# A change to a kernel

A Trainium2 kernel in raw Bass. Each change is traced through the code before it is run; then its result is given, and at the end why.

## The inputs

From the reference program:

~~~python
D_MODEL = 1024
BATCH = 1
SEQ = 512
DEPTH = 1
POOL_WINDOWS = (2, 4, 8, 16)
POOL_GROUPS = 4
POOL_GROUP_W = 128
POOL_W = POOL_GROUPS * POOL_GROUP_W
GLA_HEADS = 4
GLA_DK = 64
GLA_DV = 128
GLA_KEY = GLA_HEADS * GLA_DK
GLA_VAL = GLA_HEADS * GLA_DV
GATE_RANK = 16
GATE_NORMALIZER = 16.0
CHUNK = 64
MIX_W = POOL_W + GLA_VAL
IN_COLS = POOL_W + 2 * GLA_KEY + GLA_VAL + GATE_RANK + GLA_VAL
IN_SPLITS = (POOL_W,
             POOL_W + GLA_KEY,
             POOL_W + 2 * GLA_KEY,
             POOL_W + 2 * GLA_KEY + GLA_VAL,
             POOL_W + 2 * GLA_KEY + GLA_VAL + GATE_RANK)
MEM_LEN = 256
XATTN_HEADS = 4
XATTN_HD = D_MODEL // XATTN_HEADS
N_EXPERTS = 32
TOP_K = 4
D_FF = D_MODEL
SWIGLU_LIMIT = 7.0
SWIGLU_ALPHA = 1.702
MOE_BLOCK = 128
EPS = 1e-6
kernel_name = 'hybrid_pool_gla_xattn_moe_block'
_drawn_inputs = setup_inputs
def setup_inputs(seed: int = 0) -> dict:
    key = jax.random.key(seed)
    ks = jax.random.split(key, 24)
    L = DEPTH
    def nrm(k, shape, scale):
        return jax.random.normal(k, shape, jnp.float32) * scale
    return {
        'x': nrm(ks[0], (BATCH, SEQ, D_MODEL), 1.0),
        'mem': nrm(ks[1], (BATCH, MEM_LEN, D_MODEL), 1.0),
        'norm_mix_g': 1.0 + nrm(ks[2], (L, D_MODEL), 0.05),
        'w_in': nrm(ks[3], (L, D_MODEL, IN_COLS), D_MODEL ** -0.5),
        'w_pool': nrm(ks[4], (L, POOL_GROUPS, POOL_GROUP_W, POOL_GROUP_W), POOL_GROUP_W ** -0.5),
        'pool_scale': 1.0 + nrm(ks[5], (L, POOL_W), 0.1),
        'w_gate_up': nrm(ks[6], (L, GATE_RANK, GLA_KEY), GATE_RANK ** -0.5),
        'b_gate_up': nrm(ks[7], (L, GLA_KEY), 0.1),
        'gla_norm_g': 1.0 + nrm(ks[8], (L, GLA_DV), 0.05),
        'w_out': nrm(ks[9], (L, MIX_W, D_MODEL), MIX_W ** -0.5),
        'norm_xattn_g': 1.0 + nrm(ks[10], (L, D_MODEL), 0.05),
        'norm_mem_g': 1.0 + nrm(ks[11], (L, D_MODEL), 0.05),
        'w_xq': nrm(ks[12], (L, D_MODEL, D_MODEL), D_MODEL ** -0.5),
        'w_xk': nrm(ks[13], (L, D_MODEL, D_MODEL), D_MODEL ** -0.5),
        'w_xv': nrm(ks[14], (L, D_MODEL, D_MODEL), D_MODEL ** -0.5),
        'w_xo': nrm(ks[15], (L, D_MODEL, D_MODEL), D_MODEL ** -0.5),
        'norm_moe_g': 1.0 + nrm(ks[16], (L, D_MODEL), 0.05),
        'w_router': nrm(ks[17], (L, D_MODEL, N_EXPERTS), D_MODEL ** -0.5),
        'b_router': nrm(ks[18], (L, N_EXPERTS), 0.01),
        'w_gu': nrm(ks[19], (L, N_EXPERTS, D_MODEL, 2 * D_FF), D_MODEL ** -0.5),
        'b_gu': nrm(ks[20], (L, N_EXPERTS, 2 * D_FF), 0.01),
        'w_dn': nrm(ks[21], (L, N_EXPERTS, D_FF, D_MODEL), D_FF ** -0.5),
        'b_dn': nrm(ks[22], (L, N_EXPERTS, D_MODEL), 0.01),
        'norm_final_g': 1.0 + nrm(ks[23], (D_MODEL,), 0.05),
    }
def setup_inputs(seed=0):
    import zlib
    import numpy as np
    out = dict(_drawn_inputs(seed))
    spreads = {}
    factors = {'norm_xattn_g': 3.564, 'b_gu': 8.0, 'b_dn': 8.0}
    for name, (base, spread) in spreads.items():
        noise = np.random.default_rng([zlib.crc32(name.encode()), seed]).standard_normal(out[name].shape)
        drawn = base * np.exp(spread * noise) if base else spread * noise
        out[name] = jnp.asarray(drawn.astype(out[name].dtype))
    for name, factor in factors.items():
        out[name] = (out[name] * factor).astype(out[name].dtype)
    return out
~~~

## The kernel

This version passes the check below. Parts that the changes do not touch are left out, as marked.

~~~python
from contextlib import ExitStack
import concourse.bass as bass
from concourse import mybir
F32 = mybir.dt.float32
BF16 = mybir.dt.bfloat16
I32 = mybir.dt.int32
U32 = mybir.dt.uint32
ALU = mybir.AluOpType
ACT = mybir.ActivationFunctionType
AX = mybir.AxisListType
P = 128
EPS = 1e-6
# ... lines 13 to 15 left out
SWIGLU_LIMIT = 7.0
SWIGLU_ALPHA = 1.702
CHUNK = 64
SUB = 32
NSUB = P // SUB
NCOL = P // SUB
# ... lines 22 to 58 left out
def decoder_layer(nc, a, out):
    T, D = a["x"].shape[1:]
    M = a["mem"].shape[1]
    E = a["w_gu"].shape[1]
    F = a["w_dn"].shape[2]
    TT, KD, KF, MT = T // P, D // P, F // P, M // P
    TOPK = 4
    assert TT == NSUB
    MAX_EXTRA = T * TOPK // (P + 1)
    NBLK = E + MAX_EXTRA
    NB = NBLK + 1
    GK = 2
    NG = KD // GK
    FQ, DQ = F // NCOL, D // NCOL
    x_d = a["x"].rearrange("o (t p) d -> p (o t) d", p=P)
    mem_d = a["mem"].rearrange("o (t p) d -> p (o t) d", p=P)
    out_d = out.rearrange("o (t p) d -> p (o t) d", p=P)
    w_in_d = a["w_in"].rearrange("o (k p) n -> p (o k) n", p=P)
    wsq = {n: a[n].rearrange("o (k p) n -> p (o k) n", p=P) for n in ("w_out", "w_xq", "w_xk", "w_xv", "w_xo")}
    h3_d = nc.dram_tensor("h3_rows", (T, D), F32).ap()
    acc_d = nc.dram_tensor("acc_rows", (T * NCOL, DQ), F32).ap()
    acc_tok = acc_d.rearrange("(t p j) d -> p t (j d)", p=P, j=NCOL)
    h3_tok = h3_d.rearrange("(t p) d -> p t d", p=P)
    with ExitStack() as ctx:
        def sb(name, shape, dt=F32):
# ... lines 84 to 94 stand in the diff
        pool_s = sb("pool_s", [P, 2, PAD + T])
        gbc = sb("gbc", [P, D])
        ident = sb("ident", [P, P])
        ones = sb("ones", [P, P])
        causal = sb("causal", [P, P])
        before = sb("before", [P, P], BF16)
        ones_b = sb("ones_b", [P, P], BF16)
        w_pool = sb("w_pool_sb", [P, 4, P])
        w_gate = sb("w_gate_sb", [16, 256])
        w_rt = sb("w_router_sb", [P, KD, E])
        b_rt = sb("b_router_sb", [P, E])
        cols = sb("cols", [P, 8])
        stat = sb("stat", [P, 3, 24])
        inv_cnt = sb("inv_cnt", [P, PAD])
        eps_c = sb("eps_c", [P, 1])
# ... lines 110 to 116 stand in the diff
        assert w_in_cols == 2064
        R0, R1, R2 = W[:, 0:8192], W[:, 8192:16384], W[:, 16384:24576]
        w_u = R0[:, 0:4096].rearrange("p (k n) -> p k n", k=KD)
        w_qk = R0[:, 4096:8192].rearrange("p (k n) -> p k n", k=KD)
        w_v = R1[:, 0:4096].rearrange("p (k n) -> p k n", k=KD)
        w_r = R1[:, 4096:8192].rearrange("p (k n) -> p k n", k=KD)
        sq = [R[:, :].rearrange("p (k n) -> p k n", k=KD) for R in (R0, R1, R2)]
# ... lines 124 to 144 left out
        nrm_t = nrm[:, :].rearrange("p (t d) -> p t d", t=4)
# ... lines 146 to 177 left out
        meta = rt(3048, 8 * NB).rearrange("p (s c b) -> p s c b", s=4, c=2)
        ebc = rt(3432, NB)
        nsubf = rt(3480, NB)
        assert NB == 48 and 2 * F + D == 3072
        bias3 = KT[:, 0:6, :].rearrange("p k n -> p (k n)").bitcast(BF16)
        b_all = hflat[:, 0:3072]
        assert NB == 48 and 2 * F + D == 3072
        xg = nrm[:, 0:1024]
        a_sb = nrm[:, 1024:2048].rearrange("p (s n) -> p s n", s=4)
        y_sb = nrm[:, 2048:3072].rearrange("p (s n) -> p s n", s=4)
        up_sb = nrm[:, 3072:4096].rearrange("p (s n) -> p s n", s=4)
        xT = hflat[:, 0:1024].rearrange("p (k n) -> p k n", k=8)
        aT = hflat[:, 1024:2048].rearrange("p (s c n) -> p s c n", s=4, c=2)
# ... lines 191 to 197 stand in the diff
        x_in = [sem("x_in0"), sem("x_in1")]
        mem_in, small_in, g_in, consts = sem("mem_in"), sem("small_in"), sem("g_in"), sem("consts")
        w_landed = {n: sem(f"landed_{n}") for n in ("qk", "lr", "v", "u", "r", "w_xk", "w_xv", "w_out", "w_xq", "w_xo")}
        g_used = sem("g_used")
        sq_sum = sem("sq_sum")
        normed = sem("normed")
        gl = sem("gate_logs")
        gd = sem("gate_dve")
        kd_ready, pooled, states, osq_ready, mixed = sem("kd_ready"), sem("pooled"), sem("states"), sem("osq_ready"), sem("mixed")
        sig_ready = sem("sig_ready")
        maxed, exped, prob_ready = sem("maxed"), sem("exped"), sem("prob_ready")
        act_step, dve_step, pool_step = sem("act_step"), sem("dve_step"), sem("pool_step")
        h3_out = sem("h3_out")
        top_ready, gate_exp, mask_ready, vals_ready, vals_used = sem("top_ready"), sem("gate_exp"), sem("mask_ready"), sem("vals_ready"), sem("vals_used")
        ctl_ready = sem("ctl_ready")
        bias_in, bias_step = sem("bias_in"), sem("bias_step")
        gu_in = [sem(f"gu_in{g}") for g in range(NG)]
# ... lines 215 to 224 stand in the diff
            eng.wait_ge(bank_full[n % 8], n // 8 + 1)
            return PS[n % 8]
        def freed(job):
            return bank_free[JOB[job] % 8]
        def evacuated(eng, *job):
            n = JOB[job]
            eng.wait_ge(bank_free[n % 8], n // 8 + 1)
        NORMS = [("x", t) for t in range(TT)] + [("mem", t) for t in range(MT)] + [("x1", t) for t in range(TT)] + \
                [("x2", t) for t in range(TT)] + [("out", t) for t in range(TT)]
        NORM = {n: i for i, n in enumerate(NORMS)}
        G_LOADS = ["norm_mix_g", "norm_mem_g", "norm_xattn_g", "norm_moe_g", "norm_final_g"]
        @block.sync
        def _(sp):
            def load_g(i):
                if i:
                    sp.wait_ge(g_used, i)
                src = a[G_LOADS[i]]
                src = src if i < 4 else src.rearrange("(o d) -> o d", o=1)
                sp.dma_start(gbc[:, :], src.to_broadcast([P, D])).then_inc(g_in, 16)
            sp.dma_start(x_sb[:, 0:2, :], x_d[:, 0:2, :]).then_inc(x_in[0], 16)
            load_g(0)
            sp.dma_start(w_lr, w_in_d[:, :, 1536:1552], allow_slow_non_contiguous=True).then_inc(w_landed["lr"], 16)
            sp.dma_start(x_sb[:, 2:4, :], x_d[:, 2:4, :]).then_inc(x_in[1], 16)
            sp.dma_start(w_qk, w_in_d[:, :, 512:1024]).then_inc(w_landed["qk"], 16)
            sp.dma_start(w_v, w_in_d[:, :, 1024:1536]).then_inc(w_landed["v"], 16)
            sp.dma_start(w_u, w_in_d[:, :, 0:512]).then_inc(w_landed["u"], 16)
            sp.dma_start(w_r, w_in_d[:, :, 1552:2064]).then_inc(w_landed["r"], 16)
            for h in range(2):
                evacuated(sp, "xt", 3, h)
            sp.dma_start(V[:, :, :], mem_d).then_inc(mem_in, 16)
            load_g(1)
            full(sp, "u", 3)
            sp.dma_start(w_xk, wsq["w_xk"]).then_inc(w_landed["w_xk"], 16)
            full(sp, "r", 3)
            sp.dma_start(w_xv, wsq["w_xv"]).then_inc(w_landed["w_xv"], 16)
            load_g(2)
            full(sp, "K", 3)
            sp.dma_start(w_out, wsq["w_out"]).then_inc(w_landed["w_out"], 16)
            sp.wait_ge(mixed, 4)
            evacuated(sp, "pool", 3)
            full(sp, "o", 3)
            sp.dma_start(w_xq, wsq["w_xq"]).then_inc(w_landed["w_xq"], 16)
            load_g(3)
# ... lines 268 to 301 stand in the diff
            def step(ins):
                steps[0] += 1
                ins.then_inc(act_step, 1)
                act.wait_ge(act_step, steps[0])
            act.dma_start(cols[:, 0:4], a["pool_scale"].rearrange("o (g p) -> p (o g)", p=P),
                          allow_slow_non_contiguous=True).then_inc(small_in, 16)
# ... lines 308 to 314 left out
            act.dma_start(b_rt[:, :], a["b_router"].to_broadcast([P, E])).then_inc(small_in, 16)
            def squares(name, t, src, dst):
                n = NORM[name, t]
                step(act.activation(dst, src, ACT.Square, scale=float(D) ** -0.5, accum_out=stat[:, 0, n:n + 1]))
                act.activation(stat[:, 1, n:n + 1], stat[:, 0, n:n + 1], ACT.Sqrt, bias=eps_c[:, 0:1]).then_inc(sq_sum, 1)
            def copy_bank(job, dst, src=None, **kw):
                ps = full(act, *job)
                act.activation(dst, ps[:, :] if src is None else src(ps), ACT.Copy, **kw).then_inc(freed(job), 1)
# ... lines 323 to 341 left out
            for p in range(2):
                act.wait_ge(gd, 4 + p + 1)
                act.activation(qe[:, p, :], gc[:, p, :], ACT.Exp).then_inc(gl, 1)
                act.activation(ke[:, p, :], gc[:, p, :], ACT.Exp, scale=-1.0).then_inc(gl, 1)
                for c in range(8):
                    last = gc[:, p, c * CHUNK + CHUNK - 1:c * CHUNK + CHUNK]
                    act.activation(kd[:, p, c * CHUNK:(c + 1) * CHUNK], gc[:, p, c * CHUNK:(c + 1) * CHUNK], ACT.Exp,
                                   scale=-1.0, bias=last).then_inc(gl, 1)
# ... lines 350 to 357 left out
            for h in range(4):
# ... lines 359 to 361 left out
                act.activation(sig_r[:, h, :], mixT[:, 4 + h, :], ACT.Sigmoid).then_inc(sig_ready, 1)
            for g in range(4):
# ... lines 364 to 366 left out
                act.activation(mixT[:, g, :], ps[:, :], ACT.Copy, scale=cols[:, g:g + 1]).then_inc(freed(("pool", g)), 1)
            for c in range(4):
                copy_bank(("K", c), KT[:, 2 * c:2 * c + 2, :], lambda ps: ps[:, :].rearrange("p (a n) -> p a n", a=2))
            for h in range(4):
# ... lines 371 to 375 left out
                act.activation(pool_s[:, h % 2, 0:T], o_sb[:, h, :], ACT.Square).then_inc(osq_ready, 1)
# ... lines 377 to 409 left out
            for i, q in enumerate((slice(0, 128), slice(64, 128), slice(96, 128))):
                if i:
                    act.wait_ge(bias_step, 2 * i)
                act.activation(bias3[q, :], b_all[q, :], ACT.Copy).then_inc(bias_step, 1)
            for t in range(TT + 1):
                if t < TT:
# ... lines 416 to 420 left out
                                evacuated(act, "pt", h, m)
                    squares("x2", t, x_sb[:, t, :], nrm_t[:, t, :])
                if t:
                    copy_bank(("h3t", t - 1, 1), hT[:, 4:8, t * P - P:t * P], lambda ps: ps[:, :].rearrange("p (k n) -> p k n", k=4))
            for t in range(TT):
# ... lines 426 to 454 stand in the diff
                n = JOB[job]
                if n >= 8:
                    pe.wait_ge(bank_free[n % 8], n // 8)
                return PS[n % 8]
            def fills(job):
                return bank_full[JOB[job] % 8]
            def turn(job, src, width=P):
                ps = bank(*job)
                for i in range(4):
                    last = pe.transpose(ps[:, i * P:(i + 1) * P], src(i), ident[:, :])
# ... lines 465 to 471 left out
            for t in range(TT):
                pe.wait_ge(normed, NORM["x", t] + 1)
# ... lines 474 to 498 left out
            for t in range(2):
                pe.wait_ge(normed, NORM["mem", t] + 1)
# ... lines 501 to 510 left out
            for p in range(2):
                evacuated(pe, "kd", p)
                for c in range(2):
# ... lines 514 to 520 left out
                    last.then_inc(fills(("ds", p, c)), 1)
# ... lines 522 to 562 left out
            def residual_and_turn(product_name, turn_name, norm_name, w, behind=None):
                for t in range(TT + 1):
# ... lines 565 to 570 left out
                    if t:
                        pe.wait_ge(normed, NORM[norm_name, t - 1] + 1)
# ... lines 573 to 619 left out
            for t in range(TT + 1):
                for s in range(min(t + 1, TT)):
                    last = pe.matmul(ps[:, t * E:(t + 1) * E], before[:, :] if s == t else ones_b[:, :], maskb[:, s, :],
# ... lines 623 to 631 left out
            pe.wait_ge(vals_ready, 5)
            pe.wait_ge(consts, 6)
            ps = bank("meta")
            for s in range(4):
                last = pe.matmul(ps[:, s * 2 * NB:(s + 1) * 2 * NB], spread[:, s, :], tabv.rearrange("p c b -> p (c b)"),
                                 start=True, stop=True)
# ... lines 638 to 646 stand in the diff
            rows_turn(0)
            evacuated(pe, "meta")
            with pe.Fori(0, NBLK) as b:
                with pe.If(b < blocks):
# ... lines 651 to 657 stand in the diff
                                pe.matmul(ps, sel[:, :], bias3[:, 0:2 * F].rearrange("p (h n) -> p h n", h=2)[:, :, j * FQ:(j + 1) * FQ],
                                          start=True, stop=False)
                        for k in range(GK * g, GK * g + GK):
                            for j in range(NCOL):
# ... lines 662 to 669 stand in the diff
                                          bias3[:, 2 * F + j * DQ:2 * F + (j + 1) * DQ], start=True, stop=False)
                        for k in range(GK * g, GK * g + GK):
# ... lines 672 to 700 stand in the diff
            def step(ins):
                steps[0] += 1
                ins.then_inc(dve_step, 1)
                dve.wait_ge(dve_step, steps[0])
            def norm(name, t, src, g):
                n = NORM[name, t]
# ... lines 707 to 709 left out
                return dve.scalar_tensor_tensor(out=nrm_t[:, t, :], in0=src, scalar=stat[:, 2, n:n + 1], in1=gbc[:, :],
                                                op0=ALU.mult, op1=ALU.mult).then_inc(normed, 1)
            def copy_bank(job, dst, src=None):
                ps = full(dve, *job)
                dve.tensor_copy(dst, ps[:, :] if src is None else src(ps)).then_inc(freed(job), 1)
            def gains_used(n):
                dve.wait_ge(normed, n)
                dve.engine_nop().then_inc(g_used, 1)
# ... lines 718 to 729 left out
            dve.tensor_scalar(qg[:, 0, :], ps[:, :], float(CHUNK) ** -0.5, None, ALU.mult).then_inc(freed(("q", 0)), 1)
# ... lines 731 to 733 left out
            for p in range(2):
# ... lines 735 to 737 left out
                dve.scalar_tensor_tensor(out=gtmp[:, p, :], in0=gc[:, p, :], scalar=-1.0, in1=gc[:, p, :],
                                         op0=ALU.mult, op1=ALU.max).then_inc(gd, 1)
# ... lines 740 to 742 left out
                dve.engine_nop().then_inc(freed(("gate", p)), 1)
# ... lines 744 to 746 left out
            for p in range(2):
# ... lines 748 to 750 left out
                dve.tensor_tensor_scan(gc[:, p, :], keep, gtmp[:, p, :], 0.0, ALU.mult, ALU.add).then_inc(gd, 1)
            for p in range(2):
                base = 2 + 10 * p
                evacuated(dve, "q", p)
                evacuated(dve, "k", p)
                dve.wait_ge(gl, base + 10)
                for dst, src in ((qe, qg), (ke, kg), (kd, kg)):
# ... lines 758 to 760 left out
                    dve.tensor_tensor(dst[:, p, :], dst[:, p, :], src[:, p, :], ALU.mult).then_inc(kd_ready, 1)
# ... lines 762 to 784 left out
            for p in range(2):
                even, odd = full(dve, "ds", p, 0), full(dve, "ds", p, 1)
# ... lines 787 to 791 left out
                dve.engine_nop().then_inc(freed(("ds", p, 0)), 1)
                dve.engine_nop().then_inc(freed(("ds", p, 1)), 1)
                dve.engine_nop().then_inc(states, 1)
# ... lines 795 to 808 left out
            for h in range(4):
# ... lines 810 to 815 left out
                dve.tensor_tensor(mixT[:, 4 + h, :], sig_r[:, h, :], gc[:, 1, :], ALU.mult).then_inc(mixed, 1)
                dve.wait_ge(mixed, h + 1)
            def residual(job, t, n):
                ps = full(dve, *job)
                dve.tensor_tensor(x_sb[:, t, n * 512:(n + 1) * 512], x_sb[:, t, n * 512:(n + 1) * 512], ps[:, :],
                                  ALU.add).then_inc(freed(job), 1)
# ... lines 822 to 835 left out
            for h in range(4):
# ... lines 837 to 840 left out
                for t in range(4):
# ... lines 842 to 844 left out
                    dve.tensor_scalar(prob[:, h, t, :], prob[:, h, t, :], soft[:, 2, i:i + 1], None, ALU.mult).then_inc(prob_ready, 1)
                    if t % 2:
                        dve.engine_nop().then_inc(freed(("sc", h, t // 2)), 1)
# ... lines 848 to 850 left out
            def top_four(t):
                ps = full(dve, "lg", t)
                dve.wait_ge(consts, 5)
                dve.tensor_tensor(logits[:, t, :], ps[:, 0:E], b_rt[:, :], ALU.add).then_inc(freed(("lg", t)), 1)
                evacuated(dve, "lg", t)
                step(dve.max(top8[:, t, :], logits[:, t, :]))
                dve.tensor_scalar(gsum[:, t:t + 1], top8[:, t, 0:1], -1.0, None, ALU.mult).then_inc(top_ready, 1)
# ... lines 858 to 869 left out
            dve.tensor_tensor(maskb, prod[:, 0], prod[:, 1], ALU.add).then_inc(mask_ready, 1)
# ... lines 871 to 874 left out
            dve.tensor_copy(rank.rearrange("p t e -> p (t e)"), ps[:, 0:5 * E]).then_inc(freed(("rank",)), 1)
# ... lines 876 to 896 left out
            step(dve.tensor_tensor(vals4[:, :, :, 0, :], inblk, tokp.rearrange("p (k t b) -> p k t b", k=1, b=1).to_broadcast([P, 4, TT, NB]), ALU.mult))
            step(dve.tensor_tensor(vals4[:, :, :, 1, :], inblk,
                                   gate4.rearrange("p t (k b) -> p k t b", b=1).to_broadcast([P, 4, TT, NB]), ALU.mult))
# ... lines 900 to 902 left out
            step(dve.tensor_scalar(nsubf[:, 0:E], cnt, 0.0, None, ALU.is_gt))
            for i in range(1, NSUB):
                step(dve.scalar_tensor_tensor(out=nsubf[:, 0:E], in0=cnt, scalar=float(i * SUB), in1=nsubf[:, 0:E], op0=ALU.is_gt, op1=ALU.add))
            step(dve.memset(nsubf[:, E:NB], float(NSUB)))
            step(dve.tensor_copy(ebc[:, 0:E], iota_e[:, :]))
            xsum = inblk.rearrange("p k t b -> p (k t b)")[:, 0:(NB - E) * E].rearrange("p (i e) -> p i e", e=E)
            step(dve.tensor_tensor(xsum, xend.rearrange("p (i e) -> p i e", i=1).to_broadcast([P, NB - E, E]),
                                   iota_b[:, 0:NB - E].rearrange("p (i e) -> p i e", e=1).to_broadcast([P, NB - E, E]), ALU.is_le))
            step(dve.tensor_reduce(ebc[:, E:NB], xsum, AX.X, ALU.add))
# ... lines 912 to 917 stand in the diff
            dve.tensor_copy(tabv.rearrange("p c b -> p (c b)"), ps[:, 0:2 * NB]).then_inc(vals_ready, 1)
            dve.wait_ge(vals_ready, 5)
            dve.tensor_scalar(gidx, tabv[:, 0, :], -1.0, 0.0, ALU.add, ALU.max).then_inc(freed(("tab",)), 1)
            evacuated(dve, "tab")
            def pick_row(b):
                dve.tensor_scalar(cur_i[:, 0:1], gidx[:, bass.ds(b, 1)], 0.0, None, ALU.add).then_inc(row_picked, 1)
            def pick_bias(b):
                dve.tensor_scalar(sel[:, :], ebc[:, bass.ds(b, 1)].to_broadcast([P, SUB]), row_e[:, 0:1], None,
                                  ALU.is_equal).then_inc(sel_ready, 1)
            pick_row(0)
            pick_bias(0)
            ps = full(dve, "meta")
            dve.tensor_copy(meta.rearrange("p s c b -> p (s c b)"), ps[:, 0:8 * NB]).then_inc(freed(("meta",)), 1)
            evacuated(dve, "meta")
            row = meta[:, :, 0, :]
            empty = inblk.rearrange("p k t b -> p (k t) b")[:, 0:NSUB, :]
            step(dve.tensor_scalar(empty, row, 0.0, 16384.0, ALU.is_equal, ALU.mult))
# ... lines 935 to 976 stand in the diff
        def _(pool):
            steps = [0]
            def step(ins, s=pool_step):
                steps[0] += 1
                ins.then_inc(pool_step, 1)
                pool.wait_ge(pool_step, steps[0])
            step(pool.memset(ident[:, :], 0.0))
            pool.affine_select(out=ident[:, :], in_=ident[:, :], compare_op=ALU.not_equal, fill=1.0, base=0,
# ... lines 985 to 988 left out
            step(pool.memset(before[:, :], 1.0))
            pool.affine_select(out=before[:, :], in_=before[:, :], compare_op=ALU.is_gt, fill=0.0, base=0,
# ... lines 991 to 997 left out
            pool.nop().then_inc(consts, 1)
# ... lines 999 to 1010 left out
            pool.nop().then_inc(consts, 1)
# ... lines 1012 to 1015 left out
            for i in (0, 2, 3):
                q = slice(32 * i, 32 * i + 32)
                pool.dma_start(b_all[q, 0:2 * F], a["b_gu"][0]).then_inc(bias_in, 16)
                pool.dma_start(b_all[q, 2 * F:2 * F + D], a["b_dn"][0]).then_inc(bias_in, 16)
            for t in range(TT):
                pool.wait_ge(normed, NORM["x2", t] + 1)
                pool.dma_start(h3_tok[:, t, :], nrm_t[:, t, :]).then_inc(h3_out, 16)
                pool.dma_start(acc_tok[:, t, :], x_sb[:, t, :]).then_inc(added, 16)
            full(pool, "x2", 3, 1)
            step(pool.memset(spread.rearrange("p s q -> p (s q)"), 0.0))
            for s in range(NSUB):
                part = spread[:, s, :].rearrange("p (j r) -> p j r", j=4)
                step(pool.affine_select(out=part, in_=part, compare_op=ALU.not_equal, fill=1.0, base=-SUB * s,
                                        pattern=[[0, 4], [-1, SUB]], channel_multiplier=1))
            pool.nop().then_inc(consts, 1)
            pool.wait_ge(h3_out, 16 * TT)
            pool.wait_ge(added, 16 * TT)
            gathered_end, added_end = pool.alloc_register("gathered_end"), pool.alloc_register("added_end")
            pool.reg_mov(gathered_end, 16)
            pool.reg_mov(added_end, 16 * TT)
            def gather():
                pool.indirect_dma_start(xg, None, h3_d, bass.IndirectOffsetOnAxis(ap=cur_i[:, 0:1], axis=0)).then_inc(gathered, 16)
            pool.wait_ge(ctl_ready, 1)
            blocks = pool.value_load(ctl[0:1, 1, 63:64], min_val=E, max_val=NBLK)
            pool.wait_ge(row_picked, 1)
            gather()
# ... lines 1042 to 1056 stand in the diff
            pool.wait_ge(added, added_all)
            pool.tensor_tensor(pool_end[0:1, 1:2], eps_c[0:1, 0:1], eps_c[0:1, 0:1], ALU.add).then_inc(all_added, 1)
_INS = ["x", "mem", "norm_mix_g", "w_in", "w_pool", "pool_scale", "w_gate_up", "b_gate_up", "gla_norm_g", "w_out",
        "norm_xattn_g", "norm_mem_g", "w_xq", "w_xk", "w_xv", "w_xo", "norm_moe_g", "w_router", "b_router",
        "w_gu", "b_gu", "w_dn", "b_dn", "norm_final_g"]
def kernel(**inputs):
# ... lines 1063 to 1076 left out
~~~

## The check

Each version is built for the chip and then run in the instruction-level simulator with its race detector on. The run must end, and the outputs must be finite and agree with the reference within bounds. A version can fail by a data race, a semaphore race, a deadlock, NaN or inf, wrong values, a read of memory that it has not written, or a refusal by the build. The simulator fills memory that was never written with NaN and refuses most reads of bytes that still belong to an earlier tile.

## Change 1, to the kernel above

~~~diff
--- before.py
+++ after.py
@@ -84,11 +84,12 @@
             return ctx.enter_context(nc.sbuf_tensor(name, shape, dt))
         def sem(name):
             return ctx.enter_context(nc.semaphore(name))
-        W = sb("weights", [P, 3 * 8192])
-        x_sb = sb("x_sb", [P, TT, D])
+        big = sb("big", [P, 4 * 8192])
+        W = big[:, 0:3 * 8192]
+        x_sb = big[:, 3 * 8192:3 * 8192 + 4096].rearrange("p (t d) -> p t d", t=TT)
+        mixT = big[:, 3 * 8192 + 4096:4 * 8192].rearrange("p (k n) -> p k n", k=KD)
         nrm = sb("nrm", [P, 4096])
         hT = sb("hT", [P, KD, T])
-        mixT = sb("mixT", [P, KD, T])
         qreg = sb("qreg", [P, 4096])
         KT = sb("KT", [P, KD, M])
         V = sb("V", [P, MT, D])
@@ -110,7 +111,7 @@
         pool_end = sb("pool_end", [1, 2])
         soft = sb("soft", [P, 4, 16])
         sel = sb("sel", [P, SUB], BF16)
-        ctl = sb("ctl", [1, 2, 64], I32)
+        ctl = sb("ctl", [1, 3, 64], I32)
         cur_i = sb("cur_i", [P, 8], I32)
         cur_g = sb("cur_g", [P, 4])
         w_in_cols = a["w_in"].shape[2]
@@ -191,7 +192,7 @@
         gm_sb = hflat[:, 2048:3072].rearrange("p (s n) -> p s n", s=4)
         sg_sb = hflat[:, 3072:4096].rearrange("p (s n) -> p s n", s=4)
         wg = W[:, 0:16384].rearrange("p (k h n) -> p k h n", k=KD, h=2)
-        wd = W[:, 16384:24576].rearrange("p (k n) -> p k n", k=KF)
+        wd = big[:, 16384:32768].rearrange("p (a k n) -> p a k n", a=2, k=KF)
         PS = [ctx.enter_context(nc.psum_tensor(f"bank{i}", [P, 512], F32)) for i in range(8)]
         bank_full = [sem(f"bank_full{i}") for i in range(8)]
         bank_free = [sem(f"bank_free{i}") for i in range(8)]
@@ -215,10 +216,12 @@
         dn_in = [sem(f"dn_in{g}") for g in range(NG)]
         gu_used, dn_used = sem("gu_used"), sem("dn_used")
         row_picked, sel_ready, gathered, xt_full, xT_ready = sem("row_picked"), sem("sel_ready"), sem("gathered"), sem("xt_full"), sem("xT_ready")
-        gu_full, gate_min, sig_done, a_ready = sem("gu_full"), sem("gate_min"), sem("sig_done"), sem("a_ready")
-        at_full, aT_ready, dn_full, y_ready, added = sem("at_full"), sem("aT_ready"), sem("dn_full"), sem("y_ready"), sem("added")
+        others_done, gate_min, sig_done, a_ready = sem("others_done"), sem("gate_min"), sem("sig_done"), sem("a_ready")
+        at_full, aT_ready, y_ready, added = sem("at_full"), sem("aT_ready"), sem("y_ready"), sem("added")
+        block_added = sem("block_added")
         moe_step = sem("moe_step")
-        all_added, final_in, out_done = sem("all_added"), sem("final_in"), sem("out_done")
+        all_added, out_done = sem("all_added"), sem("out_done")
+        final_in = [sem(f"final_in{t}") for t in range(TT)]
         block = ctx.enter_context(nc.Block())
         def full(eng, *job):
             n = JOB[job]
@@ -268,34 +271,53 @@
             full(sp, "x1", 3, 1)
             sp.dma_start(w_xo, wsq["w_xo"]).then_inc(w_landed["w_xo"], 16)
             full(sp, "Q", 7)
+            def expert_rows(name, e, g):
+                return a[name][0, e].rearrange("(k p) n -> p k n", p=P)[:, GK * g:GK * g + GK, :]
+            def gate_up_tiles(g):
+                return wg[:, GK * g:GK * g + GK].rearrange("p k h n -> p k (h n)")
             for g in range(NG):
-                sp.dma_start(wd[:, GK * g:GK * g + GK, :],
-                             a["w_dn"][0, 0].rearrange("(k p) n -> p k n", p=P)[:, GK * g:GK * g + GK, :]).then_inc(dn_in[g], 16)
+                sp.dma_start(wd[:, 0, GK * g:GK * g + GK, :], expert_rows("w_dn", 0, g)).then_inc(dn_in[g], 16)
             for g in range(NG // 2, NG):
-                sp.dma_start(wg[:, GK * g:GK * g + GK].rearrange("p k h n -> p k (h n)"),
-                             a["w_gu"][0, 0].rearrange("(k p) n -> p k n", p=P)[:, GK * g:GK * g + GK, :]).then_inc(gu_in[g], 16)
+                sp.dma_start(gate_up_tiles(g), expert_rows("w_gu", 0, g)).then_inc(gu_in[g], 16)
             full(sp, "x2", 3, 1)
             for g in range(NG // 2):
-                sp.dma_start(wg[:, GK * g:GK * g + GK].rearrange("p k h n -> p k (h n)"),
-                             a["w_gu"][0, 0].rearrange("(k p) n -> p k n", p=P)[:, GK * g:GK * g + GK, :]).then_inc(gu_in[g], 16)
+                sp.dma_start(gate_up_tiles(g), expert_rows("w_gu", 0, g)).then_inc(gu_in[g], 16)
+            load_g(4)
+            sp.wait_ge(added, 16 * TT)
+            for g in range(NG):
+                if g == NG // 2:
+                    full(sp, "meta")
+                sp.wait_ge(dn_in[g], 16)
+                sp.dma_start(wd[:, 1, GK * g:GK * g + GK, :], expert_rows("w_dn", 1, g)).then_inc(dn_in[g], 16)
             sp.wait_ge(ctl_ready, 1)
             blocks = sp.value_load(ctl[0:1, 1, 63:64], min_val=E, max_val=NBLK)
-            with sp.Fori(1, NBLK) as b:
-                with sp.If(b < blocks):
-                    e = sp.value_load(ctl[0:1, 1, bass.ds(b, 1)], min_val=0, max_val=E - 1)
-                    w_gu_e = a["w_gu"][0, bass.ds(e, 1)].rearrange("o (k p) n -> p (o k) n", p=P)
-                    w_dn_e = a["w_dn"][0, bass.ds(e, 1)].rearrange("o (k p) n -> p (o k) n", p=P)
-                    for g in range(NG):
-                        sp.wait_ge(gu_used, NG * b - NG + g + 1)
-                        sp.dma_start(wg[:, GK * g:GK * g + GK].rearrange("p k h n -> p k (h n)"),
-                                     w_gu_e[:, GK * g:GK * g + GK, :]).then_inc(gu_in[g], 16)
-                    for g in range(NG):
-                        sp.wait_ge(dn_used, NG * b - NG + g + 1)
-                        sp.dma_start(wd[:, GK * g:GK * g + GK, :],
-                                     w_dn_e[:, GK * g:GK * g + GK, :]).then_inc(dn_in[g], 16)
+            def expert_of(b):
+                return sp.value_load(ctl[0:1, 1, bass.ds(b, 1)], min_val=0, max_val=E - 1)
+            def gate_up_load(b):
+                w = a["w_gu"][0, bass.ds(expert_of(b), 1)].rearrange("o (k p) n -> p (o k) n", p=P)
+                for g in range(NG):
+                    sp.wait_ge(gu_used, NG * b - NG + g + 1)
+                    sp.dma_start(gate_up_tiles(g), w[:, GK * g:GK * g + GK, :]).then_inc(gu_in[g], 16)
+            def down_load(b, buffer):
+                w = a["w_dn"][0, bass.ds(expert_of(b), 1)].rearrange("o (k p) n -> p (o k) n", p=P)
+                for g in range(NG):
+                    sp.wait_ge(dn_used, NG * b - 2 * NG + g + 1)
+                    sp.wait_ge(dn_in[g], 16 * b)
+                    sp.dma_start(wd[:, buffer, GK * g:GK * g + GK, :], w[:, GK * g:GK * g + GK, :]).then_inc(dn_in[g], 16)
+            with sp.Fori(0, NBLK // 2) as i:
+                for odd in range(2):
+                    b = 2 * i + 1 + odd
+                    with sp.If(b < blocks):
+                        gate_up_load(b)
+                    with sp.If(b + 1 < blocks):
+                        down_load(b + 1, odd)
             sp.wait_ge(all_added, 1)
-            load_g(4)
-            sp.dma_start(x_sb[:, :, :], acc_tok).then_inc(final_in, 16)
+            for t in range(TT):
+                sp.dma_start(x_sb[:, t, :], acc_tok[:, t, :]).then_inc(final_in[t], 16)
+            for t in range(TT):
+                sp.wait_ge(normed, NORM["out", t] + 1)
+                sp.dma_start(out_d[:, t, :], nrm_t[:, t, :]).then_inc(out_done, 16)
+            sp.wait_ge(out_done, 16 * TT)
         @block.scalar
         def _(act):
             steps = [0]
@@ -426,29 +448,40 @@
                 act.wait_ge(top_ready, t + 1)
                 act.activation(gate4[:, t, :], top8[:, t, 0:4], ACT.Exp, bias=gsum[:, t:t + 1],
                                accum_out=gsum[:, 4 + t:5 + t]).then_inc(gate_exp, 1)
+            def x_rows(b):
+                act.wait_ge(xt_full, 2 * b + 1)
+                act.activation(xT[:, 0:4, :], PS[4][:, :].rearrange("p (k n) -> p k n", k=4), ACT.Copy).then_inc(xT_ready, 1)
+            def a_turned(b, s):
+                act.wait_ge(at_full, NSUB * b + NSUB - s)
+                act.activation(aT[:, s, :, :].rearrange("p c n -> p (c n)"), PS[s][:, 0:256], ACT.Copy).then_inc(aT_ready, 1)
             act.wait_ge(ctl_ready, 1)
+            x_rows(0)
             blocks = act.value_load(ctl[0:1, 1, 63:64], min_val=E, max_val=NBLK)
             with act.Fori(0, NBLK) as b:
                 with act.If(b < blocks):
-                    act.wait_ge(xt_full, b + 1)
-                    for i in range(2):
-                        act.activation(xT[:, 4 * i:4 * i + 4, :], PS[i][:, :].rearrange("p (k n) -> p k n", k=4),
-                                       ACT.Copy).then_inc(xT_ready, 1)
-                    for i in range(2):
-                        act.wait_ge(gate_min, 2 * b + i + 1)
-                        act.activation(sg_sb[:, 2 * i:2 * i + 2, :], gm_sb[:, 2 * i:2 * i + 2, :], ACT.Sigmoid,
-                                       scale=SWIGLU_ALPHA).then_inc(sig_done, 1)
-                    for s in range(NSUB):
-                        act.wait_ge(at_full, NSUB * b + s + 1)
-                        act.activation(aT[:, s, :, :].rearrange("p c n -> p (c n)"), PS[4 + s][:, 0:256],
-                                       ACT.Copy).then_inc(aT_ready, 1)
-            for t in range(TT):
-                act.wait_ge(final_in, 16)
+                    n_sub = act.value_load(ctl[0:1, 0, bass.ds(b, 1)], min_val=0, max_val=NSUB)
+                    with act.If(n_sub > 2):
+                        for i, s in enumerate((3, 2)):
+                            act.wait_ge(gate_min, NSUB * b + i + 1)
+                            act.activation(sg_sb[:, s, :], gm_sb[:, s, :], ACT.Sigmoid, scale=SWIGLU_ALPHA).then_inc(sig_done, 1)
+                    with act.Else():
+                        for s in (3, 2):
+                            act.nop().then_inc(sig_done, 1)
+                    for i, s in enumerate((1, 0)):
+                        act.wait_ge(gate_min, NSUB * b + i + 3)
+                        act.activation(sg_sb[:, s, :], gm_sb[:, s, :], ACT.Sigmoid, scale=SWIGLU_ALPHA).then_inc(sig_done, 1)
+                    x_rows(b + 1)
+                    with act.If(n_sub > 2):
+                        a_turned(b, 3)
+                        a_turned(b, 2)
+                    with act.Else():
+                        for s in (3, 2):
+                            act.nop().then_inc(aT_ready, 1)
+                    a_turned(b, 1)
+                    a_turned(b, 0)
+            for t in range(TT):
+                act.wait_ge(final_in[t], 16)
                 squares("out", t, x_sb[:, t, :], nrm_t[:, t, :])
-            for t in range(TT):
-                act.wait_ge(normed, NORM["out", t] + 1)
-                act.dma_start(out_d[:, t, :], nrm_t[:, t, :]).then_inc(out_done, 16)
-            act.wait_ge(out_done, 16 * TT)
         @block.tensor
         def _(pe):
             def bank(*job):
@@ -638,9 +671,15 @@
             last.then_inc(fills(("meta",)), 1)
             def rows_turn(b):
                 pe.wait_ge(gathered, 16 * b + 16)
-                for i in range(8):
-                    last = pe.transpose(PS[i // 4][:, (i % 4) * P:(i % 4 + 1) * P], xg[:, i * P:(i + 1) * P], ident[:, :])
-                last.then_inc(xt_full, 1)
+                for h in range(2):
+                    for i in range(4):
+                        last = pe.transpose(PS[4 + h][:, i * P:(i + 1) * P], xg[:, (4 * h + i) * P:(4 * h + i + 1) * P], ident[:, :])
+                    last.then_inc(xt_full, 1)
+            def a_turn(b, s):
+                pe.wait_ge(a_ready, NSUB * b + NSUB - s)
+                for c in range(2):
+                    last = pe.transpose(PS[s][:, c * P:(c + 1) * P], a_sb[:, s, c * P:(c + 1) * P], ident[:, :])
+                last.then_inc(at_full, 1)
             pe.wait_ge(ctl_ready, 1)
             pe.wait_ge(bias_step, 5)
             blocks = pe.value_load(ctl[0:1, 1, 63:64], min_val=E, max_val=NBLK)
@@ -651,7 +690,8 @@
                     n_sub = pe.value_load(ctl[0:1, 0, bass.ds(b, 1)], min_val=0, max_val=NSUB)
                     pe.wait_ge(xT_ready, 2 * b + 2)
                     pe.wait_ge(sel_ready, b + 1)
-                    def gate_up(s, g):
+                    parity = pe.value_load(ctl[0:1, 2, bass.ds(b, 1)], min_val=0, max_val=1)
+                    def gate_up(s, g, mark=None):
                         for j in range(NCOL):
                             ps = PS[s][SUB * j:SUB * (j + 1), :].rearrange("p (h n) -> p h n", h=2)
                             if g == 0:
@@ -662,8 +702,10 @@
                                 ps = PS[s][SUB * j:SUB * (j + 1), :].rearrange("p (h n) -> p h n", h=2)
                                 last = pe.matmul(ps, xT[:, k, SUB * s:SUB * (s + 1)], wg[:, k, :, j * FQ:(j + 1) * FQ],
                                                  start=False, stop=(k == KD - 1))
+                                if mark and k == GK * g and j == 0:
+                                    last.then_inc(mark, 1)
                         return last
-                    def down(s, g):
+                    def down(s, g, buffer):
                         if g == 0:
                             for j in range(NCOL):
                                 pe.matmul(PS[4 + s][SUB * j:SUB * (j + 1), 0:DQ], sel[:, :],
@@ -672,29 +714,43 @@
                             for j in range(NCOL):
                                 last = pe.matmul(PS[4 + s][SUB * j:SUB * (j + 1), 0:DQ],
                                                  aT[:, s, k % 2, SUB * (k // 2):SUB * (k // 2 + 1)],
-                                                 wd[:, k, j * DQ:(j + 1) * DQ], start=False, stop=(k == KF - 1))
+                                                 wd[:, buffer, k, j * DQ:(j + 1) * DQ], start=False, stop=(k == KF - 1))
                         return last
                     for g in range(NG):
                         pe.wait_ge(gu_in[g], 16 * b + 16)
                         for s in range(NSUB - 1, 0, -1):
                             with pe.If(n_sub > s):
                                 gate_up(s, g)
-                        gate_up(0, g).then_inc(gu_used, 1)
-                    for s in range(NSUB):
-                        pe.wait_ge(a_ready, 2 * b + s // 2 + 1)
+                        if g == NG - 1:
+                            gate_up(0, g, mark=others_done).then_inc(gu_used, 1)
+                        else:
+                            gate_up(0, g).then_inc(gu_used, 1)
+                    with pe.If(b + 1 < blocks):
                         pe.wait_ge(y_ready, NSUB * b + NSUB)
-                        for c in range(2):
-                            last = pe.transpose(PS[4 + s][:, c * P:(c + 1) * P], a_sb[:, s, c * P:(c + 1) * P], ident[:, :])
-                        last.then_inc(at_full, 1)
+                        rows_turn(b + 1)
+                    with pe.If(n_sub > 2):
+                        a_turn(b, 3)
+                        a_turn(b, 2)
+                    with pe.Else():
+                        for s in (3, 2):
+                            pe.nop().then_inc(at_full, 1)
+                    a_turn(b, 1)
+                    a_turn(b, 0)
                     with pe.If(b + 1 < blocks):
-                        rows_turn(b + 1)
+                        pe.wait_ge(xT_ready, 2 * b + 4)
+                    pe.wait_ge(y_ready, NSUB * b + NSUB)
                     pe.wait_ge(aT_ready, NSUB * b + NSUB)
-                    for g in range(NG):
-                        pe.wait_ge(dn_in[g], 16 * b + 16)
-                        for s in range(NSUB - 1, 0, -1):
-                            with pe.If(n_sub > s):
-                                down(s, g)
-                        down(0, g).then_inc(dn_used, 1)
+                    def down_all(buffer):
+                        for g in range(NG):
+                            pe.wait_ge(dn_in[g], 16 * b + 16)
+                            for s in range(NSUB - 1, 0, -1):
+                                with pe.If(n_sub > s):
+                                    down(s, g, buffer)
+                            down(0, g, buffer).then_inc(dn_used, 1)
+                    with pe.If(parity > 0):
+                        down_all(1)
+                    with pe.Else():
+                        down_all(0)
         @block.vector
         def _(dve):
             steps = [0]
@@ -912,6 +968,9 @@
             step(dve.tensor_scalar(ebc[:, :], ebc[:, :], float(E - 1), None, ALU.min))
             step(dve.tensor_copy(ctl[0:1, 0, 0:NB], nsubf[0:1, 0:NB]))
             step(dve.tensor_copy(ctl[0:1, 1, 0:NB], ebc[0:1, 0:NB]))
+            parities = ctl[0:1, 2, :].rearrange("o (i a) -> o i a", a=2)
+            for i in range(2):
+                step(dve.memset(parities[:, :, i], i))
             step(dve.tensor_scalar(ctl[0:1, 1, 63:64], xend[0:1, E - 1:E], float(E), None, ALU.add))
             dve.engine_nop().then_inc(ctl_ready, 1)
             ps = full(dve, "tab")
@@ -935,42 +994,62 @@
             step(dve.scalar_tensor_tensor(out=row, in0=row, scalar=float(NCOL), in1=empty, op0=ALU.mult, op1=ALU.add))
             step(dve.tensor_scalar(row, row, jcol[:, 0:1], None, ALU.add))
             blocks = dve.value_load(ctl[0:1, 1, 63:64], min_val=E, max_val=NBLK)
-            PER = 2 + 2 + 2 * NSUB
+            def swiglu(b, s, i):
+                dve.tensor_scalar(gm_sb[:, s, :], PS[s][:, 0:FQ], SWIGLU_LIMIT, None, ALU.min).then_inc(gate_min, 1)
+                dve.tensor_scalar(up_sb[:, s, :], PS[s][:, FQ:2 * FQ], SWIGLU_LIMIT, -SWIGLU_LIMIT, ALU.min, ALU.max).then_inc(moe_step, 1)
+                dve.wait_ge(gate_min, NSUB * b + i + 1)
+                dve.wait_ge(moe_step, PER * b + 2 * i + 1)
+                dve.scalar_tensor_tensor(out=up_sb[:, s, :], in0=up_sb[:, s, :], scalar=1.0, in1=gm_sb[:, s, :],
+                                         op0=ALU.add, op1=ALU.mult).then_inc(moe_step, 1)
+                dve.wait_ge(moe_step, PER * b + 2 * i + 2)
+                dve.wait_ge(sig_done, NSUB * b + i + 1)
+                dve.tensor_tensor(a_sb[:, s, :], up_sb[:, s, :], sg_sb[:, s, :], ALU.mult).then_inc(a_ready, 1)
+            def x_rows(b):
+                dve.wait_ge(xt_full, 2 * b + 2)
+                dve.tensor_copy(xT[:, 4:8, :], PS[5][:, :].rearrange("p (k n) -> p k n", k=4)).then_inc(xT_ready, 1)
+            def scale(s):
+                dve.tensor_scalar(y_sb[:, s, :], PS[4 + s][:, 0:DQ], cur_g[:, s:s + 1], None, ALU.mult).then_inc(y_ready, 1)
+            PER = 2 * NSUB + 2
             for s in range(NSUB):
                 dve.engine_nop().then_inc(y_ready, 1)
+            x_rows(0)
             with dve.Fori(0, NBLK) as b:
                 with dve.If(b < blocks):
-                    base = b * PER
+                    n_sub = dve.value_load(ctl[0:1, 0, bass.ds(b, 1)], min_val=0, max_val=NSUB)
                     dve.wait_ge(gathered, 16 * b + 16)
                     pick_row(b + 1)
+                    dve.wait_ge(others_done, b + 1)
+                    with dve.If(n_sub > 2):
+                        swiglu(b, 3, 0)
+                        swiglu(b, 2, 1)
+                    with dve.Else():
+                        for s in (3, 2):
+                            dve.engine_nop().then_inc(gate_min, 1)
+                            dve.engine_nop().then_inc(moe_step, 1)
+                            dve.engine_nop().then_inc(moe_step, 1)
+                            dve.engine_nop().then_inc(a_ready, 1)
+                    swiglu(b, 1, 2)
                     dve.wait_ge(gu_used, NG * b + NG)
-                    for i in range(2):
-                        for s in (2 * i, 2 * i + 1):
-                            last = dve.tensor_scalar(gm_sb[:, s, :], PS[s][:, 0:FQ], SWIGLU_LIMIT, None, ALU.min)
-                        last.then_inc(gate_min, 1)
-                        for s in (2 * i, 2 * i + 1):
-                            last = dve.tensor_scalar(up_sb[:, s, :], PS[s][:, FQ:2 * FQ], SWIGLU_LIMIT, -SWIGLU_LIMIT, ALU.min, ALU.max)
-                        last.then_inc(moe_step, 1)
-                    for i in range(2):
-                        h = slice(2 * i, 2 * i + 2)
-                        dve.wait_ge(moe_step, base + 2)
-                        dve.wait_ge(gate_min, 2 * b + 2)
-                        dve.scalar_tensor_tensor(out=up_sb[:, h, :], in0=up_sb[:, h, :], scalar=1.0, in1=gm_sb[:, h, :],
-                                                 op0=ALU.add, op1=ALU.mult).then_inc(moe_step, 1)
-                    for i in range(2):
-                        h = slice(2 * i, 2 * i + 2)
-                        dve.wait_ge(moe_step, base + 3 + i)
-                        dve.wait_ge(sig_done, 2 * b + i + 1)
-                        dve.tensor_tensor(a_sb[:, h, :], up_sb[:, h, :], sg_sb[:, h, :], ALU.mult).then_inc(a_ready, 1)
-                    dve.wait_ge(added, 16 * NSUB * b + 16 * TT)
-                    for s in range(NSUB):
-                        dve.tensor_scalar(cur_i[:, 4 + s:5 + s], meta[:, s, 0, bass.ds(b, 1)], 0.0, None, ALU.add).then_inc(moe_step, 1)
-                        dve.tensor_scalar(cur_g[:, s:s + 1], meta[:, s, 1, bass.ds(b, 1)], 0.0, None, ALU.add).then_inc(moe_step, 1)
-                    dve.wait_ge(moe_step, base + PER)
+                    swiglu(b, 0, 3)
+                    with dve.If(b + 1 < blocks):
+                        x_rows(b + 1)
+                    dve.wait_ge(block_added, b + 1)
+                    dve.tensor_scalar(cur_i[:, 4:4 + NSUB], meta[:, :, 0, bass.ds(b, 1)].rearrange("p s o -> p (s o)"),
+                                      0.0, None, ALU.add).then_inc(moe_step, 1)
+                    dve.tensor_scalar(cur_g[:, :], meta[:, :, 1, bass.ds(b, 1)].rearrange("p s o -> p (s o)"),
+                                      0.0, None, ALU.add).then_inc(moe_step, 1)
+                    dve.wait_ge(dn_used, NG * b + 1)
+                    pick_bias(b + 1)
+                    dve.wait_ge(moe_step, PER * b + PER)
                     dve.wait_ge(dn_used, NG * b + NG)
-                    pick_bias(b + 1)
-                    for s in range(NSUB):
-                        dve.tensor_scalar(y_sb[:, s, :], PS[4 + s][:, 0:DQ], cur_g[:, s:s + 1], None, ALU.mult).then_inc(y_ready, 1)
+                    scale(0)
+                    scale(1)
+                    with dve.If(n_sub > 2):
+                        scale(2)
+                        scale(3)
+                    with dve.Else():
+                        for s in (2, 3):
+                            dve.engine_nop().then_inc(y_ready, 1)
             for t in range(TT):
                 norm("out", t, x_sb[:, t, :], 4)
         @block.gpsimd
@@ -1042,15 +1121,18 @@
             with pool.Fori(0, NBLK) as b:
                 with pool.If(b < blocks):
                     pool.wait_ge(row_picked, b + 2)
-                    pool.wait_ge(xt_full, b + 1)
+                    n_sub = pool.value_load(ctl[0:1, 0, bass.ds(b, 1)], min_val=0, max_val=NSUB)
+                    pool.wait_ge(xt_full, 2 * b + 2)
                     pool.reg_add(gathered_end, gathered_end, 16)
                     gather()
+                    pool.wait_ge(added, pool.snap(added_end))
+                    pool.nop().then_inc(block_added, 1)
                     pool.wait_ge(y_ready, NSUB * b + 2 * NSUB)
-                    pool.wait_ge(added, 16 * NSUB * b + 16 * TT)
-                    pool.reg_add(added_end, added_end, 16 * NSUB)
                     for s in range(NSUB):
-                        pool.indirect_dma_start(acc_d, bass.IndirectOffsetOnAxis(ap=cur_i[:, 4 + s:5 + s], axis=0), y_sb[:, s, :], None,
-                                                bounds_check=T * NCOL - 1, oob_is_err=False, compute_op=ALU.add).then_inc(added, 16)
+                        with pool.If(n_sub > s):
+                            pool.reg_add(added_end, added_end, 16)
+                            pool.indirect_dma_start(acc_d, bass.IndirectOffsetOnAxis(ap=cur_i[:, 4 + s:5 + s], axis=0), y_sb[:, s, :], None,
+                                                    bounds_check=T * NCOL - 1, oob_is_err=False, compute_op=ALU.add).then_inc(added, 16)
             gathered_all, added_all = pool.snap(gathered_end), pool.snap(added_end)
             pool.wait_ge(gathered, gathered_all)
             pool.tensor_tensor(pool_end[0:1, 0:1], eps_c[0:1, 0:1], eps_c[0:1, 0:1], ALU.add)
~~~

### Trace

1. The diff in order, with no judgement.
   - `big` holds `W`, `x_sb` (columns 24576 to 28671) and `mixT` (28672 to 32767).
   - `ctl` gains a third row.
   - `wd` becomes two 8192-column buffers at 16384 and 24576; buffer 1 lies on `x_sb` and `mixT`.
   - Semaphores: `gu_full`, `dn_full` go; `others_done`, `block_added` and four `final_in` come.
   - SP: early `load_g(4)`, buffer 1 prefill, loop by pairs, per-tile final load, output stores.
   - ACT: `x_rows` for bank 4, split sigmoids, `a_turned` from banks 0 to 3.
   - PE: `rows_turn` to banks 4 and 5, `a_turn` to banks 0 to 3, `mark`, `parity`.
   - DVE: `parities`, `swiglu`, `x_rows` for bank 5, `scale`, moved picks.
   - Pool: `xt_full` threshold 2b+2, `block_added`, scatters under `n_sub > s`.

2. Space: the first three tensors were 24576 + 4096 + 4096 = 32768 columns, and `big` has 32768. `ctl` grows by 256 bytes. Growth is small.

3. Does the prefill of `wd[:, 1]` overwrite live `x_sb`? g = 0, 1 cover k = 0..3, columns 24576 to 28671, exactly `x_sb`. SP first runs `sp.wait_ge(added, 16 * TT)`, that is 64. Each of Pool's four `acc_tok` stores from `x_sb` follows `normed` for its x2 tile, so the norm readers are finished too. The Trainium skill's DMA page says only the full count means landed; 64 from four DMAs is full. Closed. g = 2, 3 cover `mixT` and wait for `full(sp, "meta")`. Which scratch views lie in `mixT` is in left-out lines, so that part stays unconfirmed.

4. Early `load_g(4)` waits for `g_used` 4, the same threshold as before; its `gains_used` call is in left-out lines. The only later user of `gbc` in print is the "out" norm. No fault shows.

5. SP trips. NBLK = 32 + 2048 // 129 = 47, so i runs 0..22 and b runs 1..46. i = 0, odd = 0: gate/up of block 1 waits `gu_used` 1..4; the down load of block 2 goes to buffer 0 after `dn_used` 1..4 and `dn_in[g]` 32. i = 0, odd = 1: down load of block 3 to buffer 1 after `dn_used` 5..8. Last: b = 46, b + 1 = 47, never below `blocks`. Parity row holds 0, 1, 0, 1, matching. The wait on `dn_in[g]` before each load keeps two loads from sharing a count. Closed.

6. PE middle trip b. `others_done` rides on the first matmul of k = 6, j = 0 in `gate_up(0, 3)`, issued after the last matmuls of s = 3, 2, 1. The TensorE page of the Trainium skill says matmuls start and complete in program order, so DVE may read banks 3, 2, 1 while PE finishes bank 0. Bank 0 waits for `gu_used` 4b+4. `a_turn(b, s)` overwrites bank s after `a_ready`, which follows both DVE reads. Count for a_ready: order 3, 2, 1, 0 gives 4b+1..4b+4, equal to NSUB*b + NSUB - s. Closed.

7. Banks 4 and 5. `rows_turn(b + 1)` first waits `y_ready` 4b+4, so block b-1's scaling is over. Down products into banks 4 and 5 wait `xT_ready` 2b+4 when a next block exists, so the row copies are finished. For `rows_turn(0)`, issued before `evacuated(pe, "meta")`, the bank of "meta" depends on `JOB`, which is left out. That remains open.

8. DVE and Pool counts. `moe_step` gains 8 in the four swiglus and 2 for `cur_i`, `cur_g`: PER = 10. With n_sub ≤ 2 the Else arm gives gate_min 2, moe_step 4, a_ready 2, matching. ACT's Else gives sig_done 2 and aT_ready 2; PE's gives at_full 2; DVE's last Else gives y_ready 2. `block_added` reaches b+1 once scatters of earlier blocks have landed, which protects `cur_i` and `y_sb`. These balance.

9. `xt_full` has new counting. Its only increments are in `rows_turn`: `last.then_inc(xt_full, 1)` twice per call. `rows_turn(0)` runs before the loop: value 2. Inside the loop it runs under `with pe.If(b + 1 < blocks)`. Trip b = 0 gives 4; trip b = 20 gives 44. Trip b = blocks - 1 gives nothing, so the final value is 2 * blocks (for blocks = 40, 80).

10. Do all waiters on `xt_full` respect the skipped last call?
    - Pool waits 2b+2; at the last trip that is 2 * blocks = 80. Met.
    - DVE waits 2(b+1)+2, but its call is under `with dve.If(b + 1 < blocks)`. Skipped at the last trip.
    - ACT has, directly in the body of `with act.If(b < blocks)`, the bare line `x_rows(b + 1)`, whose wait is `act.wait_ge(xt_full, 2 * b + 1)` with b replaced by b+1: 2b+3. For b = 0 it needs 3 of 4; for b = 20 it needs 43 of 44; for b = 39 it needs 81 of 80.

11. Could the 81st increment still come? PE at b = 39 skips `rows_turn(40)`. For b ≥ 40 its `If(b < blocks)` is false. No other engine increments `xt_full`. ACT therefore stops before `a_turned(39, 1)` and `a_turned(39, 0)`. `aT_ready` lacks at least the last two counts, so PE stops at `pe.wait_ge(aT_ready, NSUB * b + NSUB)`. Then `dn_used` stays short, DVE stops at `dn_used` NG*b+1, Pool stops at `y_ready` 4b+8, `all_added` never rises, and SP stops. The old ACT loop waited for b+1 at its head for block b only, so this overrun is new. Even blocks = 47 gives 95 needed against 94.

12. Final stage, briefly: each x_sb tile waits for its own `final_in[t]`, and the stores wait for `normed`; SP ends on `out_done` 64. The loop stall keeps it from being reached.

13. Weighing. Two places are open only through left-out lines: scratch in `mixT` beneath buffer 1, and the "meta" bank against banks 4 and 5. A conflict there would be met earlier, but no printed line shows one. The ACT wait for `xt_full` = 2 * blocks + 1 against a final 2 * blocks fails on every schedule and for every routing. The forecast is that the run stalls in the last live block, with all five engines waiting.

Verdict before the run: it deadlocks (chance of passing: 2 in 100).

### Result

The version deadlocked.

~~~text
DeadlockException: Deadlock detected!
simulate(): machine quiescent with 6 timeline(s) still parked — deadlock:
  Core 0: PE waits for ACT, ACT waits for PE.
  The program has branches, so an instruction said to be still to come may never run.
  Core 0: PE is stuck at I-2136 (CompareAndBranch, just before kernel.py:711): aT_ready (Sem178) is 124 and must be >= 128. ACT I-746 (Activation, kernel.py:456) adds 1 on each pass of its loop, and ACT is stuck in that loop at I-740; 5 more instructions would add to it.
  Core 0: ACT is stuck at I-740 (Activation, kernel.py:453): xt_full (Sem171) is 64 and must be >= 65. PE I-2093 (Matmult, kernel.py:676) adds 1 on each pass of its loop, and PE is stuck in that loop at I-2136; 1 more instruction would add to it.
  Core 0: DVE is stuck at I-3702 (FusedRegOps, just before kernel.py:984): dn_used (Sem167) is 124 and must be >= 125. PE I-2197 (Matmult, kernel.py:715) adds 1 on each pass of its loop, and PE is stuck in that loop at I-2136; 7 more instructions would add to it.
  Core 0: PL is stuck at I-3591 (CompareAndBranch, just before kernel.py:1134): y_ready (Sem179) is 128 and must be >= 132. DVE I-3364 (TensorScalarPtr, kernel.py:1011) adds 1 on each pass of its loop, and DVE is stuck in that loop at I-3702; 5 more instructions would add to it.
  Core 0: SP is stuck at I-349 (DMACopy, kernel.py:316): all_added (Sem183) is 0 and must be >= 1. PL I-3633 (TensorTensor, kernel.py:1140) would add 1, but comes 24 instructions after I-3591, where PL is stuck.
~~~

## Trying a fix

Steps 10 and 11 found this fault. With blocks = 32, ACT's unguarded x_rows(b + 1) at b = 31 needs xt_full 65 of 64; PE then holds at aT_ready 124 of 128. The call needs the guard that PE and DVE already use; no other printed wait lacks it.

~~~diff
--- before.py
+++ after.py
@@ -471,5 +471,6 @@
                         act.wait_ge(gate_min, NSUB * b + i + 3)
                         act.activation(sg_sb[:, s, :], gm_sb[:, s, :], ACT.Sigmoid, scale=SWIGLU_ALPHA).then_inc(sig_done, 1)
-                    x_rows(b + 1)
+                    with act.If(b + 1 < blocks):
+                        x_rows(b + 1)
                     with act.If(n_sub > 2):
                         a_turned(b, 3)
~~~

In the last live trip ACT now skips the copy that has no producer and reaches its four aT_ready increments, which release PE, DVE, Pool and SP in turn. Earlier trips keep every count: xT_ready still gains two for each next block, and PE's wait for 2b + 4 is guarded too. The blocks before the last have already run without a report. The remaining risk is the unrun final stage, with its separate final_in loads, and wrong values from scratch beneath buffer 1. Chance of passing: 90 in 100.

The patched version passed the check.

The run confirms the cause: with the one call guarded, the version passes, so the final stage that the deadlock hid also agrees with the reference in the simulator; it was not run on a chip. The patch cures the fault. Only the copy for a block that does not exist is left out, so no overlap and no part of the change is given up. PE waits for xT_ready twice in its body: for 2b + 2 at the head, which the previous trip's copies serve, and for 2b + 4 under the guard. The skipped copy leaves neither wait short.

## Why change 1 failed

Wherever a wait runs, the increments that it needs must run too: the condition of the wait must imply theirs. `rows_turn(b + 1)` stands under `b + 1 < blocks`, and the ACT wait for it stood only under `b < blocks`, which does not imply that.

In the old kernel ACT waited only for block b, at the head of its body, and `rows_turn(0)` or the previous trip served that wait. A chip would hang too: no instruction can raise the semaphore, and the Trainium skill's page on debugging hangs names unsatisfiable waits as a usual cause.

The trace in hindsight. The forecast was right, by the real cause. Step 10 decided it, and step 11 excluded a later increment; both hold.

The message makes the count in step 11 exact: all four increments of `aT_ready` are missing, since 128 − 124 = 4. The run had 32 blocks where the example had 40, and the shortfall of one in `xt_full` is the same.

Steps 3 and 7 left two doubts on left-out lines: scratch in `mixT`, and the "meta" bank. The deadlock alone does not settle them. The patched version keeps the printed lines concerned and passes, so the simulator's check found no fault there; it was not run on a chip.

To carry over. When a loop's work for block b + 1 is moved into trip b, check on the last live trip, engine by engine, that every wait that is reached has its increments. A guard on the wait that implies the guard on the increments does this, and so does an `Else` arm that makes the same increments.
